# A change to a kernel

A Trainium2 kernel in raw Bass. Each change is traced through the code before it is run; then its result is given, and at the end why.

## The inputs

From the reference program:

~~~python
D_MODEL = 1024
BATCH = 1
SEQ = 512
DEPTH = 1
N_HEADS = 8
HEAD_DIM = 64
V_DIM = 2 * HEAD_DIM
QK_WIDTH = N_HEADS * 2 * HEAD_DIM
ATTN_WIDTH = N_HEADS * V_DIM
Q_BLOCK = 128
SSM_WIDTH = D_MODEL // 2
SSM_GROUP = 16
SSM_GROUPS = SSM_WIDTH // SSM_GROUP
SSM_STATE = 64
DT_MIN = 1e-3
DT_MAX = 1e-1
D_FF = 4 * D_MODEL
N_BUCKETS = 32
MAX_DISTANCE = 128
EPS = 1e-6
IN_WIDTH = 2 * QK_WIDTH + ATTN_WIDTH + SSM_WIDTH + 2 * D_MODEL
SPLITS = [QK_WIDTH, 2 * QK_WIDTH, 2 * QK_WIDTH + ATTN_WIDTH,
          2 * QK_WIDTH + ATTN_WIDTH + SSM_WIDTH,
          2 * QK_WIDTH + ATTN_WIDTH + SSM_WIDTH + D_MODEL]
kernel_name = 'hybrid_diffattn_s5_gated_block'
~~~

The reference program's inputs, by name, type and shape:

~~~text
x: float32 [1, 512, 1024]
g_mix: float32 [1, 1024]
w_in: float32 [1, 1024, 5632]
lambda_q1: float32 [1, 64]
lambda_k1: float32 [1, 64]
lambda_q2: float32 [1, 64]
lambda_k2: float32 [1, 64]
subln_g: float32 [1, 128]
rel_bias: float32 [32, 8]
ssm_a_re: float32 [1, 32, 64]
ssm_a_im: float32 [1, 32, 64]
ssm_log_dt: float32 [1, 32]
ssm_b_re: float32 [1, 32, 64, 16]
ssm_b_im: float32 [1, 32, 64, 16]
ssm_c_re: float32 [1, 32, 16, 64]
ssm_c_im: float32 [1, 32, 16, 64]
ssm_d: float32 [1, 512]
w_glu: float32 [1, 512, 2048]
w_out: float32 [1, 1024, 1024]
g_mlp: float32 [1, 1024]
w1: float32 [1, 1024, 4096]
w2: float32 [1, 4096, 1024]
g_final: float32 [1024]
~~~

## The kernel

This version passes the check below. Parts that the changes do not touch are left out, as marked.

~~~python
import math
from contextlib import ExitStack
import numpy as np
import concourse.bass as bass
from concourse import mybir
from concourse.alu_op_type import AluOpType as ALU
ACT = mybir.ActivationFunctionType
F32 = mybir.dt.float32
F32R = mybir.dt.float32r
P = 128
SEQ, D_MODEL = 512, 1024
N_HEADS, HEAD_DIM, V_DIM = 8, 64, 128
SSM_WIDTH, SSM_GROUP, SSM_GROUPS, SSM_STATE = 512, 16, 32, 64
# ... lines 14 to 18 left out
TOK = SEQ // P
KT = D_MODEL // P
UT = SSM_WIDTH // P
PAIRS = SSM_GROUPS // 2
CHUNK = 8
# ... lines 24 to 29 stand in the diff
U_BT, U_TAPS, U_DRIVE = 10, 13, 15
CHUNKS_FF, UPS, TILES = 4, 8, 4
PRODUCTS = 7
STEPS = UPS + 2 * PRODUCTS
N_UNITS = U_MLP + STEPS * CHUNKS_FF
A11, A12, A22, S1, S2, S3, S4 = range(7)
ORDER = (A11, A12, S2, S1, S3, S4, A22)
PLUS = 10
LAST_FF = CHUNKS_FF - 1
COL_Q, COL_K, COL_V, COL_U, COL_GA, COL_GS = 0, 1024, 2048, 3072, 3584, 4608
B_SCORE, B_WT, B_O, B_QK, B_Y, B_S, B_T = 0, 2, 3, 4, 5, 4, 4
def bucket_onehot():
    rel = SEQ - 1 - np.arange(BIAS_W)
# ... lines 43 to 48 left out
def build(nc, x, g_mix, w_in, lambda_q1, lambda_k1, lambda_q2, lambda_k2, subln_g, rel_bias,
# ... lines 50 to 61 left out
    def sem(name):
        return ctx.enter_context(nc.semaphore(name))
# ... lines 64 to 73 left out
    BT = sb("BT", [P, PAIRS, 2, P])
    UTc = sb("UTc", [P, PAIRS, P])
    CL = sb("CL", [P, 2, PAIRS, CHUNK + 1, SSM_GROUP])
    S = sb("S", [P, 2, PAIRS, CHUNKS])
    qT = sb("qT", [P, 2, SEQ])
    kT = sb("kT", [P, 2, SEQ])
    bias = sb("bias", [P, 2, SEQ])
# ... lines 81 to 88 left out
    cols = sb("cols", [P, 2 * KT + UT])
# ... lines 90 to 92 left out
    ms = sb("ms", [P, 3, 2, TOK])
    rstd = sb("rstd", [P, 3, TOK])
# ... lines 95 to 102 left out
    eps_t = sb("eps_t", [P, 1])
# ... lines 104 to 111 left out
    frow = sb("frow", [N_HEADS, BIAS_W], offset=pt + 20992)
# ... lines 113 to 138 left out
    gT_hi = sb("gT_hi", [P, UT, SEQ], F32R, offset=at["qT"])
    gT_lo = sb("gT_lo", [P, UT, SEQ], F32R, offset=at["bias"])
    zt = sb("zt", [P, 2, SEQ], offset=at["Pm"] + 4096)
    x2 = sb("x2", [P, TOK, D_MODEL], offset=at["BT"])
# ... lines 143 to 145 left out
    fa_hi = sb("fa_hi", [P, 7, TILES, 256], F32R, offset=at["mixA"])
    fa_lo = sb("fa_lo", [P, 7, TILES, 256], F32R, offset=at["S"])
    fr = sb("fr", [P, 2, SEQ], offset=at["mixA"] + 28672)
    diag = sb("diag", [P, TOK, P], offset=at["mixA"] + 28672)
    ones = sb("ones", [P, P], offset=at["mixA"] + 28672 + 2048)
    fs = sb("fs", [P, 2, 2, SEQ], offset=at["CL"])
    gfin = sb("gfin", [P, D_MODEL], offset=at["CL"] + 8192)
    fsum = sb("fsum", [P, 4, 256], offset=at["CL"] + 12288)
    whole = sb("whole", [P, 2, SEQ], offset=at["CL"] + 12288)
    junk = sb("junk", [P, 512], offset=at["wT"])
    rows_rstd = sb("rows_rstd", [P, SEQ], offset=at["wT"] + 2048)
    ps = ctx.enter_context(nc.psum_tensor("ps", [P, 8, 512], F32))
    g1_col, g2_col, d_col = cols[:, 0:KT], cols[:, KT:2 * KT], cols[:, 2 * KT:2 * KT + UT]
# ... lines 159 to 170 stand in the diff
    raw_in = [sem(f"raw_in{i}") for i in range(RING)]
    w_hi_done = sem("w_hi_done"); w_lo_done = sem("w_lo_done"); unit_used = sem("unit_used")
    ident_set = sem("ident_set"); tiles_set = sem("tiles_set")
    x_squared = sem("x_squared"); x_sq = sem("x_sq"); ms_sum = sem("ms_sum")
    scale_ready = sem("scale_ready"); x_rt = sem("x_rt"); x_rstd = sem("x_rstd"); x_scaled = sem("x_scaled")
    turned = sem("turned"); hT_hi_done = sem("hT_hi_done"); hT_lo_done = sem("hT_lo_done")
    u_ready = sem("u_ready"); u_copied = sem("u_copied")
    nat_ready = sem("nat_ready"); nat_copied = sem("nat_copied"); nat_added = sem("nat_added")
    gates_done = sem("gates_done"); zt_used = sem("zt_used")
    cols_turned = sem("cols_turned"); cols_copied = sem("cols_copied")
    prep = sem("prep"); lam_dots = sem("lam_dots"); args_ready = sem("args_ready")
    prm_ready = sem("prm_ready"); prm_copied = sem("prm_copied"); prep_act = sem("prep_act")
    prm_turned = sem("prm_turned")
    bb_done = sem("bb_done"); bb_spread = sem("bb_spread"); spread_set = sem("spread_set"); c_turned = sem("c_turned"); c_packed = sem("c_packed")
    u_stored = sem("u_stored"); u_loaded = sem("u_loaded"); u_paired = sem("u_paired"); ut_turned = sem("ut_turned"); ut_copied = sem("ut_copied")
    BL_done = sem("BL_done"); bt_turned = sem("bt_turned"); bt_copied = sem("bt_copied"); CL_done = sem("CL_done")
    taps_mm = sem("taps_mm"); taps_set = sem("taps_set"); taps_stored = sem("taps_stored"); toep_in = sem("toep_in")
    drive_mm = sem("drive_mm"); drive_read = sem("drive_read"); states_done = sem("states_done")
    CL_kept = sem("CL_kept"); CL_crossed = sem("CL_crossed"); S_turned = sem("S_turned")
    y_mm = sem("y_mm"); y_copied = sem("y_copied"); y_stored = sem("y_stored"); y_loaded = sem("y_loaded"); y_ordered = sem("y_ordered")
    y_turned = sem("y_turned"); gelu_done = sem("gelu_done")
# ... lines 192 to 205 left out
    def unit_source(u):
# ... lines 207 to 219 left out
        if u < U_MLP:
            return row_unit(w_out, 256 * ((u - U_OUT) % 4), 512 * ((u - U_OUT) // 4))
    NATS = 3 * 12
# ... lines 223 to 234 left out
    B11, B12, B22, B21 = (raw_pair(m) for m in range(4))
    def raw_landed(eng, c, m, down):
        if m < RING:
            eng.wait_ge(raw_in[m], 16 * (U_MLP // RING + 2 * c + down + 1))
        else:
# ... lines 240 to 259 stand in the diff
        if c < 2:
            return U_V + 4 * c + 3
        if c < 4:
            return U_GA + 4 * (c - 2) + 3
        if c < 6:
# ... lines 265 to 282 left out
    def wait_rows(eng, c, t):
        if t < TOK - 1:
            eng.wait_ge(nat_ready, (TOK - 1) * c + t + 1)
        else:
            eng.wait_ge(unit_used, last_unit(c) + 1)
    def slot_units(n):
        h, i = n // TOK, n % TOK
        if i % 2 == 0 and h < N_HEADS - 1:
# ... lines 291 to 293 left out
    def _(sp):
        for t in range(TOK):
            sp.dma_start(mixA[:, t, :], x[0, P * t:P * t + P, :]).then_inc(x_in[t], 16)
        def load_raw(u):
            if u >= RING:
                sp.wait_ge(w_lo_done, u - RING + 1)
            dst = raw[:, u % RING, :]
            src = unit_source(u)
            sp.dma_start(dst.rearrange("p (k n) -> p k n", k=src.shape[1]), src).then_inc(raw_in[u % RING], 16)
        def load_bias(h):
            if h >= 2:
                sp.wait_ge(score_read, 2 * TOK * (h - 1))
# ... lines 306 to 313 stand in the diff
                         (ssm_a_re[0].rearrange("(i two) s -> i (two s)", two=2), prm[:, 0, :]),
                         (ssm_a_im[0].rearrange("(i two) s -> i (two s)", two=2), prm[:, 1, :])):
            sp.dma_start(dst, src).then_inc(prm_in, 16)
        for src, dst in ((bass.AP(subln_g.tensor, 0, [[0, P], [1, V_DIM]]), gsub[:, :]),
                         (bass.AP(lambda_q1.tensor, 0, [[0, P], [1, HEAD_DIM]]), lamv[:, 0, 0, :]),
                         (bass.AP(lambda_k1.tensor, 0, [[0, P], [1, HEAD_DIM]]), lamv[:, 0, 1, :]),
                         (bass.AP(lambda_q2.tensor, 0, [[0, P], [1, HEAD_DIM]]), lamv[:, 1, 0, :]),
                         (bass.AP(lambda_k2.tensor, 0, [[0, P], [1, HEAD_DIM]]), lamv[:, 1, 1, :]),
# ... lines 322 to 328 left out
            sp.dma_start(dst, src).then_inc(consts_in, 16)
        def load_u():
            sp.wait_ge(u_stored, 16)
            for g2 in range(2):
                src = bass.AP(u_dram.tensor, 256 * g2, [[CHUNK * SSM_WIDTH, CHUNKS], [SSM_WIDTH, CHUNK], [1, 256]])
# ... lines 334 to 338 left out
        def load_toep():
# ... lines 340 to 342 left out
            for t in range(CHUNK):
                src = bass.AP(taps_dram.tensor, SSM_GROUP * (CHUNK - 1 - t),
                              [[row, SSM_GROUP], [SSM_GROUP * row, SSM_GROUPS], [1, P]])
                sp.dma_start(toep[SSM_GROUP * t:SSM_GROUP * t + SSM_GROUP, :, :], src).then_inc(toep_in, 16)
        def cross_cl():
            sp.wait_ge(CL_done, 2)
            sp.dma_start(CLx[64:128, 0, :, :], CL[0:64, 1, :, 1:CHUNK + 1, :].rearrange("p i t h -> p i (t h)")).then_inc(CL_crossed, 16)
            sp.dma_start(CLx[0:64, 1, :, :], CL[64:128, 0, :, 1:CHUNK + 1, :].rearrange("p i t h -> p i (t h)")).then_inc(CL_crossed, 16)
        def turn_states():
            sp.wait_ge(states_done, 2)
            for g2 in range(2):
                for ri in range(2):
                    sp.dma_start(Sx[64 * ri:64 * ri + 64, g2, :, :], S[64 * g2:64 * g2 + 64, ri, :, :]).then_inc(S_turned, 16)
        def move_y():
            sp.wait_ge(y_copied, UT)
            for g2 in range(2):
                dst = bass.AP(y_dram.tensor, 256 * g2, [[CHUNK * SSM_WIDTH, CHUNKS], [SSM_WIDTH, CHUNK], [1, 256]])
                src = y_sb[64 * g2:64 * g2 + 64, :, :, :].rearrange("p t i h -> p t (i h)")
                sp.dma_start(dst, src).then_inc(y_stored, 16)
        def load_y():
            sp.wait_ge(y_stored, 32)
# ... lines 364 to 372 stand in the diff
            if u == U_QK:
                load_bias(0)
                load_bias(1)
            if u == U_QK + 1:
# ... lines 377 to 383 left out
            if U_QK + 6 <= u < U_QK + 6 + 2 * (N_HEADS - 2) and u % 2 == 0:
                load_bias((u - U_QK - 6) // 2 + 2)
            if u == U_OUT:
                sp.wait_ge(y_mm, UT)
                for t in range(TOK):
                    sp.dma_start(x2[:, t, :], x[0, P * t:P * t + P, :]).then_inc(x_again, 16)
                sp.dma_start(gfin[:, :], bass.AP(g_final.tensor, 0, [[0, P], [1, D_MODEL]])).then_inc(gfin_in, 16)
        def load_block(m, src):
            landed = raw_in[m] if m < RING else raw2_in[m - RING]
            sp.dma_start(raw_slot(m).rearrange("p (k n) -> p k n", k=src.shape[1]), src).then_inc(landed, 16)
        for c in range(CHUNKS_FF):
            for n in range(UPS):
                if c == 0 and n < RING:
                    sp.wait_ge(w_lo_done, U_MLP + n - RING + 1)
                elif c == 0:
                    sp.wait_ge(y_turned, UT)
                else:
                    sp.wait_ge(w_sum, 4 * c)
                    sp.wait_ge(w_lo_done, product_unit(c - 1, (2, 4, 5, 6)[n // 2], n % 2) + 1)
                load_block(n, up_source(c, n))
            for m in range(UPS):
# ... lines 405 to 415 stand in the diff
    def last_half(t):
        return 1 if t < 2 else 0
    def half_cols(t, which):
        h = last_half(t) if which else 1 - last_half(t)
        return slice(512 * h, 512 * h + 512)
    def gain_rows(eng, mult, t, done):
        eng.wait_ge(plus_done, PLUS * LAST_FF + 7 + t)
        mult(xg[:, t, :], x2[:, t, half_cols(t, 1)], gfin[:, half_cols(t, 1)], ALU.mult).then_inc(done, 1)
    @block.gpsimd
    def _(pool):
        nc.gpsimd.memset(ident[:, :], 0.0).then_inc(ident_set, 1)
        nc.gpsimd.memset(eps_t[:, :], EPS).then_inc(tiles_set, 1)
# ... lines 428 to 433 left out
        for u in range(U_V):
# ... lines 435 to 441 left out
        pool.wait_ge(u_loaded, 32)
        nc.gpsimd.tensor_copy(u_pairs[:, :, :, :], u_nat[:, :, :, :].rearrange("p t i h -> p i t h")).then_inc(u_paired, 1)
        pool.wait_ge(y_loaded, 16)
        for t in range(TOK):
# ... lines 446 to 455 stand in the diff
        def col(src):
            return src.rearrange("(k p) -> k p", p=P)
        act.wait_ge(tiles_set, 2)
        nc.scalar.activation(osq[:, 0:1], eps_t[:, :], ACT.Sqrt)
        for src, dst in ((col(g_mix[0]), cols_nat[0:KT, :]), (col(g_mlp[0]), cols_nat[KT:2 * KT, :]),
                         (col(ssm_d[0]), cols_nat[2 * KT:, :])):
            act.dma_start(dst, src).then_inc(cols_in, 16)
        for t in range(TOK):
            act.wait_ge(x_in[t], 16)
            nc.scalar.activation(V[:, t, :], mixA[:, t, :], ACT.Square,
                                 accum_out=ms[:, 0, 0, t:t + 1]).then_inc(x_squared, 1)
            act.wait_ge(x_squared, t + 1)
            nc.scalar.activation(ms[:, 0, 1, t:t + 1], ms[:, 0, 0, t:t + 1], ACT.Sqrt, bias=eps_t[:, :],
                                 scale=1.0 / D_MODEL).then_inc(x_rt, 1)
        act.wait_ge(cols_turned, 1)
        nc.scalar.activation(cols[:, :], ps[:, turn_bank(0, KT - 1), 0:2 * KT + UT],
                             ACT.Identity).then_inc(cols_copied, 1)
# ... lines 473 to 489 left out
        for u in range(U_SSM, U_V):
# ... lines 491 to 498 left out
            if u == 2:
                act.wait_ge(args_ready, 3)
                nc.scalar.activation(prm[:, 6, :], prm[:, 8, :], ACT.Sin).then_inc(prep_act, 1)
                nc.scalar.activation(prm[:, 5, :], prm[:, 9, :], ACT.Sin, bias=halfpi[0:PAIRS, :],
                                     scale=-1.0).then_inc(prep_act, 1)
# ... lines 504 to 513 left out
        def copy_c():
            for ri in range(2):
                act.wait_ge(c_turned, ri + 1)
                for g2 in range(2):
                    rows = slice(64 * g2, 64 * g2 + 64)
                    src = ps[rows, 4 + ri, :].rearrange("p (t j g h) -> p (t j) g h", t=UT, g=2, h=SSM_GROUP)
                    nc.scalar.activation(c_pk[rows, ri, :, :], src[:, :, g2, :], ACT.Identity).then_inc(c_packed, 1)
        def copy_ut():
            for n in range(UT):
                act.wait_ge(ut_turned, n + 1)
                nc.scalar.activation(UTc[:, 4 * n:4 * n + 4, :].rearrange("p i c -> p (i c)"),
                                     ps[:, ut_bank(n), :], ACT.Identity).then_inc(ut_copied, 1)
        def keep_cl():
            act.wait_ge(CL_done, 2)
            for g2 in range(2):
                rows = slice(64 * g2, 64 * g2 + 64)
                nc.scalar.activation(CLx[rows, g2, :, :], CL[rows, g2, :, 1:CHUNK + 1, :].rearrange("p i t h -> p i (t h)"),
                                     ACT.Identity).then_inc(CL_kept, 1)
        def copy_bt(ri):
            for n in range(UT):
                act.wait_ge(bt_turned, UT * ri + n + 1)
                nc.scalar.activation(BT[:, 4 * n:4 * n + 4, ri, :],
                                     ps[:, B_S + n, :].rearrange("p (i s) -> p i s", i=4),
                                     ACT.Identity).then_inc(bt_copied, 1)
        for u in range(U_V, U_QK):
            split_hi(u + 2)
# ... lines 540 to 546 stand in the diff
            if u == U_BT + 1:
                copy_bt(0)
            if u == U_BT + 2:
                copy_bt(1)
            if u == U_BT + 3:
                keep_cl()
            if last:
                for t in range(TOK):
                    wait_rows(act, c, t)
                    if c < 2:
                        nc.scalar.activation(V[:, t, 512 * c:512 * c + 512], ps[:, t, :],
                                             ACT.Identity).then_inc(nat_copied, 1)
                    else:
                        if c == 2:
                            act.wait_ge(bt_turned, 2 * UT)
                        nc.scalar.activation(mixA[:, t, 512 * (c - 2):512 * (c - 1)], ps[:, t, :], ACT.Tanh,
                                             scale=0.5).then_inc(nat_copied, 1)
        def copy_qk(v):
# ... lines 565 to 572 left out
            nc.scalar.activation(dst, ps[:, qk_bank(v), :], ACT.Identity,
                                 scale=(HEAD_DIM ** -0.5 if v % 2 == 0 else 1.0)).then_inc(qk_copied, 1)
        def exps(n):
            L = P * (n % TOK + 1)
            act.wait_ge(nmax_ready, n + 1)
            for m in range(2):
                nc.scalar.activation(Pm[:, n % 2, m, 0:L], Pm[:, n % 2, m, 0:L], ACT.Exp,
                                     bias=nmx[:, n % 2, m:m + 1],
# ... lines 581 to 592 left out
        def square_o(h):
            act.wait_ge(pv_done, TOK * (h + 1))
            for i in range(TOK):
# ... lines 596 to 598 left out
                nc.scalar.activation(osq[:, :], ps[:, B_O, P * i:P * i + P], ACT.Square,
                                     scale=rinv[:, n % 8, 0:1],
                                     accum_out=ssq[:, i, h:h + 1]).then_inc(o_squared, 1)
        def gate_tanh(c, t):
            wait_rows(act, c, t)
            nc.scalar.activation(mixS[:, t, 512 * (c - 4):512 * (c - 3)], ps[:, gate_bank(c, t), :], ACT.Tanh,
                                 scale=0.5).then_inc(nat_copied, 1)
# ... lines 606 to 627 left out
        nc.scalar.activation(ssq[:, :, :], ssq[:, :, :], ACT.Sqrt, bias=eps_t[:, :],
                             scale=1.0 / V_DIM).then_inc(rsub_step, 1)
# ... lines 630 to 662 left out
        def row_stats(g, slot, half, t, before):
            if before:
                act.wait_ge(x_sq, before)
            nc.scalar.activation(junk[:, :], x2[:, t, 512 * half:512 * half + 512], ACT.Square,
                                 accum_out=ms[:, g, slot, t:t + 1]).then_inc(x_sq, 1)
        act.wait_ge(nat_added, 3 * TOK)
        for t in range(TOK):
            row_stats(1, 0, 0, t, t)
# ... lines 671 to 673 left out
        for t in range(TOK):
            row_stats(1, 1, 1, t, TOK + t)
        def step_hi(g, src):
            act.wait_ge(unit_used, U_MLP + g - RING + 1)
            nc.scalar.activation(w_hi[:, g % RING, :], src, ACT.Identity).then_inc(w_hi_done, 1)
        def up_hi(c, n):
            if c < CHUNKS_FF:
                raw_landed(act, c, n, 0)
                step_hi(STEPS * c + n, raw_slot(n))
        def product_hi(c, j, i):
            if j in (0, 1, 5):
# ... lines 685 to 691 stand in the diff
            if q >= 2:
                act.wait_ge(f_lo_done, 3 * (q - 1))
            nc.scalar.activation(fs[:, q % 2, n % 2, :], fr[:, n % 2, :], ACT.Square).then_inc(f_sq, 1)
        def f_hi(c, n):
            q, b = n // 2, (n // 2) % 2
            act.wait_ge(f_sq, UPS * c + n + 1)
            if n % 2 == 0:
                out, src = fa_hi[:, A11, q, :], fs[:, b, 0, 0:256]
            else:
                out, src = fa_hi[:, A12:A22 + 1, q, :], fs[:, b, 1, :].rearrange("p (a t) -> p a t", a=2)
            nc.scalar.activation(out, src, ACT.Identity).then_inc(f_hi_done, 1)
        def sums_hi(c, q):
            act.wait_ge(f_sum, 4 * (TILES * c + q + 1))
            nc.scalar.activation(fa_hi[:, S1:S4 + 1, q, :], fsum[:, :, :], ACT.Identity).then_inc(f_hi_done, 1)
        up_hi(0, 2)
        act.wait_ge(x_sq, 2 * TOK)
        act.wait_ge(ms_sum, 1)
        nc.scalar.activation(ms[:, 1, 1, :], ms[:, 1, 1, :], ACT.Sqrt, bias=eps_t[:, :],
                             scale=1.0 / D_MODEL).then_inc(x_rt, 1)
        up_hi(0, 3)
        act.wait_ge(rstd_spread, 1)
# ... lines 713 to 719 stand in the diff
            act.wait_ge(plus_done, PLUS * LAST_FF + 7 + t)
            row_stats(2, 1, last_half(t), t, 3 * TOK + t)
            act.wait_ge(x_sq, 3 * TOK + t + 1)
            act.wait_ge(x_rt, TOK + 2)
            nc.scalar.activation(ms[:, 2, 1, t:t + 1], ms[:, 2, 1, t:t + 1], ACT.Sqrt,
                                 bias=ms[:, 2, 0, t:t + 1], scale=1.0 / D_MODEL).then_inc(x_rt, 1)
        for c in range(CHUNKS_FF):
            for n in range(UPS):
                if n + 2 < UPS:
                    if c or n >= 2:
                        up_hi(c, n + 2)
                else:
                    product_hi(c, 0, n + 2 - UPS)
# ... lines 733 to 739 left out
            for j in range(PRODUCTS):
                if j == 0:
                    product_hi(c, 1, 0)
                    square_f(c, UPS - 1)
                    f_hi(c, UPS - 1)
                    product_hi(c, 1, 1)
                    sums_hi(c, TILES - 1)
# ... lines 747 to 769 stand in the diff
        steps = [0]
        def link(ins):
            steps[0] += 1
            ins.then_inc(prep, 1)
        def settle():
            dve.wait_ge(prep, steps[0])
        TT, TS, STT = nc.vector.tensor_tensor, nc.vector.tensor_scalar, nc.vector.scalar_tensor_tensor
        def turn_lo(g, k, gain):
            dve.wait_ge(hT_hi_done, KT * g + k + 1)
            src, hi = ps[:, turn_bank(g, k), :], hT_hi[:, k, :].bitcast(F32)
            if gain is None:
                ins = TT(hT_lo[:, k, :], src, hi, ALU.subtract)
            else:
                ins = STT(out=hT_lo[:, k, :], in0=src, scalar=gain[:, k:k + 1], in1=hi,
                          op0=ALU.mult, op1=ALU.subtract)
            ins.then_inc(hT_lo_done, 1)
        for t in range(TOK):
            dve.wait_ge(x_rt, t + 1)
            nc.vector.reciprocal(rstd[:, 0, t:t + 1], ms[:, 0, 1, t:t + 1]).then_inc(x_rstd, 1)
            dve.wait_ge(x_rstd, t + 1)
            TS(mixA[:, t, :], mixA[:, t, :], rstd[:, 0, t:t + 1], None, ALU.mult).then_inc(x_scaled, 1)
# ... lines 791 to 831 left out
        link(STT(out=prow(RED), in0=prow(TURNS), scalar=-C1, in1=prow(TH), op0=ALU.mult, op1=ALU.add))
        settle()
        link(STT(out=prow(RED), in0=prow(TURNS), scalar=-C2, in1=prow(RED), op0=ALU.mult, op1=ALU.add))
        settle()
        link(STT(out=prow(RED), in0=prow(TURNS), scalar=-C3, in1=prow(RED), op0=ALU.mult, op1=ALU.add))
# ... lines 837 to 839 left out
        STT(out=prow(ABS), in0=prow(RED), scalar=-1.0, in1=prow(RED), op0=ALU.mult,
            op1=ALU.max).then_inc(args_ready, 1)
# ... lines 842 to 928 left out
        for ri in range(2):
            for g2 in range(2):
                rows, cols = slice(64 * g2, 64 * g2 + 64), slice(16 * g2, 16 * g2 + 16)
# ... lines 932 to 950 left out
        STT(out=CL[:, 1, :, :, :], in0=CL[:, 1, :, :, :], scalar=-1.0, in1=cl_t[:, :, :, :],
            op0=ALU.mult, op1=ALU.subtract).then_inc(CL_done, 2)
# ... lines 953 to 1015 left out
        for k, (src, e) in enumerate(((in_re, er), (in_im, ei), (in_im, er), (in_re, ei))):
# ... lines 1017 to 1038 left out
        TT(S[:, 1, :, 1:], chunks(t[1]), chunks(t[3]), ALU.add).then_inc(states_done, 1)
        def gate_a(c):
            for t in range(TOK):
                dve.wait_ge(nat_copied, TOK * (2 + c) + t + 1)
                g = mixA[:, t, 512 * c:512 * c + 512].rearrange("p (h v) -> p h v", v=V_DIM)
                STT(out=g, in0=g, scalar=1.0, in1=gsub[:, :].unsqueeze(1).to_broadcast([P, 4, V_DIM]),
                    op0=ALU.add, op1=ALU.mult).then_inc(gates_done, 1)
        split_lo_to(U_QK + 2)
        gate_a(0)
        split_lo_to(U_QK + 3)
        gate_a(1)
        split_lo_to(U_QK + 4)
        def pre(n):
# ... lines 1052 to 1058 stand in the diff
                nc.vector.tensor_tensor_reduce(
                    out=Pm[:, n % 2, m, 0:L], in0=ps[:, B_SCORE + m, 0:L],
                    in1=bias[:, h % 2, SEQ - L:SEQ], scale=1.0, scalar=-3e38,
                    op0=ALU.add, op1=ALU.max, accum_out=mx[:, n % 2, m:m + 1]).then_inc(score_read, 1)
            dve.wait_ge(score_read, 2 * n + 2)
            TS(nmx[:, n % 2, :], mx[:, n % 2, :], -1.0, None, ALU.mult).then_inc(nmax_ready, 1)
        def post(n):
# ... lines 1066 to 1069 left out
            STT(out=cfac[:, n % 2, :], in0=rinv[:, n % 8, 1:2], scalar=sums[:, n % 2, 0:1], in1=nlam[:, 0:1],
                op0=ALU.mult, op1=ALU.mult).then_inc(att_step, 1)
            dve.wait_ge(att_step, 3 * n + 2)
            STT(out=Pm[:, n % 2, 0, 0:L], in0=Pm[:, n % 2, 1, 0:L], scalar=cfac[:, n % 2, :],
                in1=Pm[:, n % 2, 0, 0:L], op0=ALU.mult, op1=ALU.add).then_inc(att_step, 1)
# ... lines 1075 to 1105 left out
        for half in range(2):
            cols = slice(512 * half, 512 * half + 512)
# ... lines 1108 to 1140 left out
        def add_chunk(c, index):
            for t in range(TOK):
                wait_rows(dve, c, t)
                cols = slice(512 * (c % 2), 512 * (c % 2) + 512)
                TT(x2[:, t, cols], x2[:, t, cols], ps[:, t, :], ALU.add).then_inc(nat_added, 1)
# ... lines 1146 to 1153 left out
            turn_lo(2, k, g2_col)
        def step_lo(g, src):
            dve.wait_ge(w_hi_done, U_MLP + g + 1)
            TT(w_lo[:, g % RING, :], src, w_hi[:, g % RING, :].bitcast(F32), ALU.subtract).then_inc(w_lo_done, 1)
        def up_lo(c, n):
# ... lines 1159 to 1165 stand in the diff
            STT(out=fr[:, n % 2, :], in0=ps[:, up_bank(c, n), :], scalar=0.0, in1=rows_rstd[:, :],
                op0=ALU.max, op1=ALU.mult).then_inc(f_relu, 1)
        def f_lo(c, n):
            q, b = n // 2, (n // 2) % 2
            if n % 2 == 0:
                op, src = slice(A11, A11 + 1), fs[:, b, 0:1, 0:256]
            else:
                op, src = slice(A12, A22 + 1), fs[:, b, 1, :].rearrange("p (a t) -> p a t", a=2)
            dve.wait_ge(f_hi_done, 3 * (TILES * c + q) + n % 2 + 1)
            TT(fa_lo[:, op, q, :], src, fa_hi[:, op, q, :].bitcast(F32), ALU.subtract).then_inc(f_lo_done, 1)
        def sums_f(c, q):
            b, done = q % 2, 4 * (TILES * c + q)
            a11, a21, a12, a22 = (fs[:, b, x, 256 * t:256 * t + 256] for x, t in ((0, 0), (0, 1), (1, 0), (1, 1)))
            s1, s2, s3, s4 = (fsum[:, k, :] for k in range(4))
            dve.wait_ge(f_sq, UPS * c + 2 * q + 2)
            dve.wait_ge(f_lo_done, 3 * (TILES * c + q))
            TT(s1, a21, a22, ALU.add).then_inc(f_sum, 1)
            TT(s3, a11, a21, ALU.subtract).then_inc(f_sum, 1)
            dve.wait_ge(f_sum, done + 1)
            TT(s2, s1, a11, ALU.subtract).then_inc(f_sum, 1)
            dve.wait_ge(f_sum, done + 3)
# ... lines 1187 to 1195 left out
        def sum_t3(c):
            for m in (4, 5):
                raw_landed(dve, c, m, 1)
            dve.wait_ge(w_sum, 4 * c + 1)
            TT(B12, B22, B12, ALU.subtract).then_inc(w_sum, 1)
        def sum_t2(c):
            dve.wait_ge(w_sum, 4 * c + 2)
            dve.wait_ge(w_lo_done, product_unit(c, 0, 1) + 1)
            TT(B11, B12, B11, ALU.add).then_inc(w_sum, 1)
        def sum_t4(c):
            dve.wait_ge(w_sum, 4 * c + 3)
            dve.wait_ge(w_lo_done, product_unit(c, 1, 1) + 1)
            TT(B21, B21, B11, ALU.subtract).then_inc(w_sum, 1)
        def plus(c, j, t, row, side, before):
            product_done(dve, c, j, t)
            dve.wait_ge(plus_done, max(0, before))
            cols = slice(512 * side, 512 * side + 512)
            TT(x2[:, row, cols], x2[:, row, cols], ps[:, product_bank(c, j, t), :], ALU.add).then_inc(plus_done, 1)
        def plus_p2(c):
            for t in range(2):
                plus(c, 1, t, t, 0, PLUS * (c - 1) + 1 + t)
        def plus_p5(c):
# ... lines 1218 to 1269 stand in the diff
                dve.wait_ge(rows_gained, 1)
            else:
                dve.wait_ge(last_gained, 1)
            TS(x2[:, t, half_cols(t, 1)], xg[:, t, :], rstd[:, 2, t:t + 1], None, ALU.mult).then_inc(out_ready_hi, 1)
        up_lo(0, 2)
        dve.wait_ge(x_sq, 2 * TOK)
        TT(ms[:, 1, 1, :], ms[:, 1, 0, :], ms[:, 1, 1, :], ALU.add).then_inc(ms_sum, 1)
# ... lines 1277 to 1279 left out
        dve.wait_ge(x_rt, TOK + 1)
        nc.vector.reciprocal(rstd2[:, :], ms[:, 1, 1, :]).then_inc(scale_ready, 1)
# ... lines 1282 to 1287 left out
        for c in range(CHUNKS_FF):
            for n in range(UPS):
# ... lines 1290 to 1297 left out
                else:
                    product_lo(c, 0, n + 2 - UPS)
# ... lines 1300 to 1313 left out
                    sum_t2(c)
            relu_f(c, UPS - 1)
            product_lo(c, 1, 0)
            f_lo(c, UPS - 1)
            product_lo(c, 1, 1)
# ... lines 1319 to 1327 stand in the diff
                        up_lo(c + 1, i)
# ... lines 1329 to 1354 stand in the diff
    @block.tensor
    def _(pe):
        def mm3(dst, a_hi, a_lo, b_hi, b_lo, start, stop):
            nc.tensor.matmul(dst, a_hi, b_hi, start=start, stop=False)
# ... lines 1359 to 1669 left out
        def up(c, n):
# ... lines 1671 to 1680 left out
            for k in range(KT):
                if c == 0 and n == 0:
                    if k == 4:
                        turn(2, range(4, 8), x2, nat_added, 4 * TOK)
# ... lines 1685 to 1689 left out
        def product(c, j):
            op = ORDER[j]
            pe.wait_ge(f_lo_done, 3 * TILES * c + (10, 11, 12, 12, 12, 12, 12)[j])
            for t in range(2):
                bank, rows = product_bank(c, j, t), slice(P * t, P * t + P)
                if c == 0 and j in (0, 2, 4):
                    if j == 0:
                        pe.wait_ge(f_relu, 3 + t)
                    elif j == 2:
                        pe.wait_ge(rows_rstd_set, 1)
                    else:
                        pe.wait_ge(hT_lo_done, 2 * KT + t + 1)
                if j == 1:
# ... lines 1703 to 1714 stand in the diff
                        pe.wait_ge(w_lo_done, u + 1)
                    for k2 in range(2):
                        q, w = 2 * i + k2, slice(512 * k2, 512 * k2 + 512)
                        ends = j in (1, 3, 5, 6) or c == LAST_FF
                        begins = q == 0 and (j in (1, 3, 5, 6) or c == 0)
                        mm = mm3(ps[:, bank, :], fa_hi[:, op, q, rows], fa_lo[:, op, q, rows],
                                 w_hi[:, u % RING, w], w_lo[:, u % RING, w], begins, ends and q == TILES - 1)
                    if t == 1:
                        unit_done(mm)
                if t == 0:
                    mm.then_inc(nat_ready, 1)
        for c in range(CHUNKS_FF):
            for n in range(UPS):
                up(c, n)
# ... lines 1729 to 1735 stand in the diff
        'w_glu', 'w_out', 'g_mlp', 'w1', 'w2', 'g_final']
def kernel(**inputs):
    import concourse.bacc as bacc
    from concourse.bass_utils import run_bass_kernel_spmd
    nc = bacc.Bacc("TRN2", target_bir_lowering=False, num_devices=1)
# ... lines 1741 to 1743 left out
    for name, a in given.items():
        arrays[f"in_{name}"] = a
        ap = nc.dram_tensor(f"in_{name}", a.shape, mybir.dt.from_np(a.dtype), kind="ExternalInput").ap()
        args.append(ap[0] if name in ("w_in", "w_glu", "w_out", "w1", "w2") else ap)
    out = nc.dram_tensor("out", (1, SEQ, D_MODEL), F32, kind="ExternalOutput").ap()
# ... lines 1749 to 1751 left out
~~~

## The check

Each version is built for the chip and then run in the instruction-level simulator with its race detector on. The run must end, and the outputs must be finite and agree with the reference within bounds. A version can fail by a data race, a semaphore race, a deadlock, NaN or inf, wrong values, a read of memory that it has not written, or a refusal by the build. The simulator fills memory that was never written with NaN and refuses most reads of bytes that still belong to an earlier tile. The race detector takes semaphore waits and drains, with what follows from them, as order. Queue order serves between TensorE's matmuls and transposes, except in the row-tile case below; on another engine it does not order a compute instruction's write after an earlier compute instruction's read, whatever the distance. It also counts as data races, when nothing orders them, two engines on one PSUM bank and 32-partition quadrant, reads included; two matmuls from different row tiles of one tiling mode into one bank and quadrant; and two Pool instructions in which different Q7 cores both read or both write the same 16 partitions, the cores being counted from each operand's start partition. A wait on an engine's compute instruction covers its earlier compute instructions. Most reads of SBUF or PSUM bytes last written under another tensor's name are refused, padding included.

## Change 1, to the kernel above

~~~diff
--- before.py
+++ after.py
@@ -24,6 +24,7 @@
 CHUNKS = SEQ // CHUNK
 TAPS = 2 * CHUNK - 1
 BIAS_W = 640
+SKEW = 32
 BLOCKS = N_HEADS * TOK
 RING = 4
 U_SSM, U_V, U_GA, U_QK, U_GS, U_GLU, U_OUT, U_MLP = 0, 4, 12, 20, 36, 44, 52, 60
@@ -159,12 +160,13 @@
     u_dram = nc.dram_tensor("u_dram", [SEQ, SSM_WIDTH], F32, kind="Internal").ap()
     y_dram = nc.dram_tensor("y_dram", [SEQ, SSM_WIDTH], F32, kind="Internal").ap()
     taps_dram = nc.dram_tensor("taps_dram", [SSM_WIDTH, TAPS * SSM_GROUP], F32, kind="Internal").ap()
-    frow_dram = nc.dram_tensor("frow_dram", [N_HEADS, P, BIAS_W], F32, kind="Internal").ap()
+    frow_dram = nc.dram_tensor("frow_dram", [N_HEADS, SKEW, BIAS_W], F32, kind="Internal").ap()
     x_in = [sem(f"x_in{t}") for t in range(TOK)]; cols_in = sem("cols_in"); x_again = sem("x_again")
     out_stored = sem("out_stored")
     raw2_in = [sem(f"raw2_in{i}") for i in range(RING)]
     diag_set = sem("diag_set"); rstd_spread = sem("rstd_spread"); rows_rstd_set = sem("rows_rstd_set")
-    f_sum = sem("f_sum"); w_sum = sem("w_sum"); plus_done = sem("plus_done"); joined = sem("joined"); out_rows = sem("out_rows"); whole_set = sem("whole_set")
+    f_sum = sem("f_sum"); w_sum = sem("w_sum"); plus_done = sem("plus_done"); whole_set = sem("whole_set"); p1_joined = sem("p1_joined"); p6_joined = sem("p6_joined")
+    c12_joined = sem("c12_joined"); p7_joined = sem("p7_joined"); c22_joined = sem("c22_joined"); c21_joined = sem("c21_joined")
     consts_in = sem("consts_in"); prm_in = sem("prm_in"); gfin_in = sem("gfin_in")
     frow_out = sem("frow_out"); frow_done = sem("frow_done"); frow_mm = sem("frow_mm")
     bias_in = [sem(f"bias_in{i}") for i in range(2)]
@@ -240,20 +242,22 @@
             eng.wait_ge(raw2_in[m - RING], 16 * (2 * c + down + 1))
     def up_unit(c, n):
         return U_MLP + STEPS * c + n
+    def turn_of(c, j):
+        return 7 - j if c == LAST_FF and j in (3, 4) else j
     def product_unit(c, j, i):
-        return U_MLP + STEPS * c + UPS + 2 * j + i
+        return U_MLP + STEPS * c + UPS + 2 * turn_of(c, j) + i
     def product_raw(j, i):
         return (raw_slot(i), raw_slot(6 + i), raw_slot(i), T1_w[:, i, :], raw_slot(2 + i), raw_slot(4 + i),
                 raw_slot(6 + i))[j]
     def up_bank(c, n):
         return (6, 7, 0, 1, 6, 7, 6, 7)[n] if c == 0 else 6 + n % 2
     def product_bank(c, j, t):
-        if c == LAST_FF and j == 6:
-            return t
+        if c == LAST_FF and j >= 5:
+            return 2 * (j - 5) + t
         return (0, 6, 2, 6, 4, 6, 6)[j] + t
     def product_done(eng, c, j, t):
         if t == 0:
-            eng.wait_ge(nat_ready, NATS + PRODUCTS * c + j + 1)
+            eng.wait_ge(nat_ready, NATS + PRODUCTS * c + turn_of(c, j) + 1)
         else:
             eng.wait_ge(unit_used, product_unit(c, j, 1) + 1)
     def last_unit(c):
@@ -306,8 +310,9 @@
             else:
                 sp.wait_ge(taps_mm, 1)
                 sp.wait_ge(frow_done, 16)
-            src = bass.AP(frow_dram.tensor, h * P * BIAS_W + P - 1, [[BIAS_W - 1, P], [1, SEQ]])
-            sp.dma_start(bias[:, h % 2, :], src).then_inc(bias_in[h % 2], 16)
+            for p0 in range(0, P, SKEW):
+                src = bass.AP(frow_dram.tensor, h * SKEW * BIAS_W + P - 1 - p0, [[BIAS_W - 1, SKEW], [1, SEQ]])
+                sp.dma_start(bias[p0:p0 + SKEW, h % 2, :], src).then_inc(bias_in[h % 2], 16)
         for u in range(RING):
             load_raw(u)
         for src, dst in ((ssm_log_dt[0].rearrange("(i two) -> i two", two=2), dtt[:, 0, :]),
@@ -364,9 +369,9 @@
             sp.dma_start(y_nat[:, :, :], y_dram.rearrange("(t p) n -> p t n", p=P)).then_inc(y_loaded, 16)
         for u in range(RING, U_MLP):
             load_raw(u)
-            if u == U_V + 4:
+            if u == U_V + 5:
                 load_u()
-            if u == U_DRIVE:
+            if u == U_DRIVE + 1:
                 cross_cl()
             if u == U_QK - 1:
                 store_taps()
@@ -405,11 +410,8 @@
                 sp.wait_ge(w_lo_done, up_unit(c, m) + 1)
                 load_block(m, down_source(c, m))
         for t in range(TOK):
-            if t < 2:
-                sp.wait_ge(out_rows, 2 * t + 2)
-            else:
-                sp.wait_ge(out_ready, t - 1)
-                sp.wait_ge(out_ready_hi, t - 1)
+            sp.wait_ge(out_ready, t + 1)
+            sp.wait_ge(out_ready_hi, t + 1)
             sp.dma_start(out[0, P * t:P * t + P, :], x2[:, t, :]).then_inc(out_stored, 16)
         sp.wait_ge(out_stored, 16 * TOK)
     N_PRM, N_CONST, N_COLS = 3, 13, 3
@@ -446,10 +448,19 @@
             nc.gpsimd.tensor_copy(y_rows[:, t, :, :, :].rearrange("p i g h -> p g i h"),
                                   y_nat[:, t, :].rearrange("p (g i h) -> p g i h", g=2, i=PAIRS)).then_inc(y_ordered, 1)
         pool.wait_ge(gfin_in, 16)
-        for t in range(2, TOK):
+        def gain_first(t):
             pool.wait_ge(x_sq, 2 * TOK + t + 1)
             nc.gpsimd.tensor_tensor(x2[:, t, half_cols(t, 0)], x2[:, t, half_cols(t, 0)], gfin[:, half_cols(t, 0)],
                                     ALU.mult).then_inc(gained, 1)
+        for t in range(2):
+            gain_first(t)
+        for t in range(2):
+            pool.wait_ge(p7_joined, t + 1)
+            pool.wait_ge(plus_done, PLUS * (LAST_FF - 1) + 9 + t)
+            nc.gpsimd.tensor_tensor(x2[:, 2 + t, 0:512], x2[:, 2 + t, 0:512], whole[:, t, :],
+                                    ALU.add).then_inc(c21_joined, 1)
+        for t in range(2, TOK):
+            gain_first(t)
         gain_rows(pool, nc.gpsimd.tensor_tensor, 2, rows_gained)
     @block.scalar
     def _(act):
@@ -540,7 +551,7 @@
             c, last = (u - U_V) // 4, (u - U_V) % 4 == 3
             if u == U_V + 2:
                 act.wait_ge(frow_out, 2)
-                act.dma_start(frow_dram, frow[:, :].unsqueeze(1).to_broadcast([N_HEADS, P, BIAS_W])).then_inc(frow_done, 16)
+                act.dma_start(frow_dram, frow[:, :].unsqueeze(1).to_broadcast([N_HEADS, SKEW, BIAS_W])).then_inc(frow_done, 16)
                 copy_c()
             if u == U_V + 4:
                 copy_ut()
@@ -685,7 +696,7 @@
                 raw_landed(act, c, (0, 6, None, None, None, 4)[j] + i, 1)
             else:
                 act.wait_ge(w_sum, 4 * c + {2: 3, 3: 1, 4: 2, 6: 4}[j])
-            step_hi(STEPS * c + UPS + 2 * j + i, product_raw(j, i))
+            step_hi(product_unit(c, j, i) - U_MLP, product_raw(j, i))
         def square_f(c, n):
             q = TILES * c + n // 2
             act.wait_ge(f_relu, UPS * c + n + 1)
@@ -713,7 +724,7 @@
         nc.scalar.activation(rows_rstd[:, :], ps[:, 2, :], ACT.Identity).then_inc(rows_rstd_set, 1)
         def scale_out(t):
             act.wait_ge(x_rstd, TOK + t + 1)
-            act.wait_ge(gained, t - 1)
+            act.wait_ge(gained, t + 1)
             nc.scalar.activation(x2[:, t, half_cols(t, 0)], x2[:, t, half_cols(t, 0)], ACT.Identity,
                                  scale=rstd[:, 2, t:t + 1]).then_inc(out_ready, 1)
         def last_stats(t):
@@ -747,23 +758,32 @@
                     continue
                 for i in range(2):
                     if j + 1 < PRODUCTS:
-                        product_hi(c, j + 1, i)
+                        product_hi(c, turn_of(c, j + 1), i)
                     else:
                         up_hi(c + 1, i)
+                if c == LAST_FF and j == 2:
+                    act.wait_ge(f_lo_done, 3 * TILES * CHUNKS_FF)
+                    for t in range(2):
+                        product_done(act, c, 0, t)
+                        nc.scalar.activation(whole[:, t, :], ps[:, t, :], ACT.Identity).then_inc(whole_set, 1)
                 if c == LAST_FF and j == 4:
-                    act.wait_ge(joined, 2)
+                    act.wait_ge(p1_joined, 2)
                     for t in range(2):
                         row_stats(2, 0, 0, t, 2 * TOK + t)
-        for t in range(2, TOK):
-            act.wait_ge(joined, 6 + 3 * (t - 2) + 3)
-            row_stats(2, 0, 1, t, 2 * TOK + t)
-        act.wait_ge(x_sq, 3 * TOK)
-        nc.scalar.activation(ms[:, 2, 0, :], ms[:, 2, 0, :], ACT.Identity, bias=eps_t[:, :],
-                             scale=1.0 / D_MODEL).then_inc(x_rt, 1)
-        for t in range(TOK):
-            last_stats(t)
-            if t == 3:
-                scale_out(2)
+                if c == LAST_FF and j == 5:
+                    for t in range(2, TOK):
+                        act.wait_ge(plus_done, PLUS * LAST_FF + 1 + t)
+                        row_stats(2, 0, 1, t, 2 * TOK + t)
+                    act.wait_ge(x_sq, 3 * TOK)
+                    nc.scalar.activation(ms[:, 2, 0, :], ms[:, 2, 0, :], ACT.Identity, bias=eps_t[:, :],
+                                         scale=1.0 / D_MODEL).then_inc(x_rt, 1)
+        last_stats(0)
+        last_stats(1)
+        scale_out(0)
+        last_stats(2)
+        scale_out(1)
+        scale_out(2)
+        last_stats(3)
         scale_out(3)
     @block.vector
     def _(dve):
@@ -1052,7 +1072,7 @@
             h, i = n // TOK, n % TOK
             L = P * (i + 1)
             dve.wait_ge(score_ready, n + 1)
-            dve.wait_ge(bias_in[h % 2], 16 * (h // 2 + 1))
+            dve.wait_ge(bias_in[h % 2], 16 * (P // SKEW) * (h // 2 + 1))
             if n >= 2:
                 dve.wait_ge(wT_ready, n - 1)
             for m in range(2):
@@ -1159,7 +1179,7 @@
             if c < CHUNKS_FF:
                 step_lo(STEPS * c + n, raw_slot(n))
         def product_lo(c, j, i):
-            step_lo(STEPS * c + UPS + 2 * j + i, product_raw(j, i))
+            step_lo(product_unit(c, j, i) - U_MLP, product_raw(j, i))
         def relu_f(c, n):
             dve.wait_ge(unit_used, up_unit(c, n) + 1)
             dve.wait_ge(f_sq, max(0, UPS * c + n - 1))
@@ -1218,52 +1238,48 @@
             for t in range(2):
                 plus(c, 3, t, t, 1, PLUS * (c - 1) + 7 + t)
                 plus(c, 3, t, 2 + t, 1, PLUS * (c - 1) + 4 + 2 * t)
+        def last_p5(side):
+            for t in range(2):
+                dve.wait_ge(c12_joined if side == 0 else c22_joined, t + 1)
+                plus(LAST_FF, 3, t, 2 * side + t, 1, 0)
         def plus_p3(c, t):
-            if c == LAST_FF:
-                dve.wait_ge(joined, 5 + t)
-            plus(c, 5, t, t, 1, PLUS * c + 3 + 2 * t)
+            plus(c, 5, t, t, 1, PLUS * c + (5 + t if c == LAST_FF else 3 + 2 * t))
         def plus_p4(c, t):
             if c == LAST_FF:
-                dve.wait_ge(joined, 8 + 3 * t)
+                dve.wait_ge(c21_joined, t + 1)
             plus(c, 6, t, 2 + t, 0, PLUS * (c - 1) + 9 + t)
-        def join(out, a, b):
-            TT(out, a, b, ALU.add).then_inc(joined, 1)
         def join_p1():
             for t in range(2):
                 product_done(dve, LAST_FF, 0, t)
                 dve.wait_ge(plus_done, PLUS * LAST_FF + 1 + t)
-                join(x2[:, t, 0:512], x2[:, t, 0:512], ps[:, t, :])
+                TT(x2[:, t, 0:512], x2[:, t, 0:512], ps[:, t, :], ALU.add).then_inc(p1_joined, 1)
         def join_p6():
             for t in range(2):
-                dve.wait_ge(f_lo_done, 3 * TILES * CHUNKS_FF)
                 product_done(dve, LAST_FF, 2, t)
-                nc.vector.tensor_copy(whole[:, t, :], ps[:, t, :]).then_inc(whole_set, 1)
+                dve.wait_ge(whole_set, t + 1)
+                TT(whole[:, t, :], whole[:, t, :], ps[:, 2 + t, :], ALU.add).then_inc(p6_joined, 1)
             for t in range(2):
-                dve.wait_ge(whole_set, t + 1)
-                join(whole[:, t, :], whole[:, t, :], ps[:, 2 + t, :])
-            for t in range(2):
-                dve.wait_ge(joined, 3 + t)
-                dve.wait_ge(plus_done, PLUS * LAST_FF + 3 + 2 * t)
-                join(x2[:, t, 512:1024], x2[:, t, 512:1024], whole[:, t, :])
+                dve.wait_ge(p6_joined, t + 1)
+                dve.wait_ge(plus_done, PLUS * (LAST_FF - 1) + 7 + t)
+                TT(x2[:, t, 512:1024], x2[:, t, 512:1024], whole[:, t, :], ALU.add).then_inc(c12_joined, 1)
         def join_p7():
             for t in range(2):
                 product_done(dve, LAST_FF, 4, t)
-                dve.wait_ge(joined, 5 + t)
-                join(whole[:, t, :], whole[:, t, :], ps[:, 4 + t, :])
-                dve.wait_ge(joined, 7 + 3 * t)
-                dve.wait_ge(plus_done, PLUS * LAST_FF + 4 + 2 * t)
-                join(x2[:, 2 + t, 0:512], x2[:, 2 + t, 0:512], whole[:, t, :])
-                join(x2[:, 2 + t, 512:1024], x2[:, 2 + t, 512:1024], whole[:, t, :])
+                dve.wait_ge(c12_joined, t + 1)
+                TT(whole[:, t, :], whole[:, t, :], ps[:, 4 + t, :], ALU.add).then_inc(p7_joined, 1)
+            for t in range(2):
+                dve.wait_ge(p7_joined, t + 1)
+                dve.wait_ge(plus_done, PLUS * (LAST_FF - 1) + 4 + 2 * t)
+                TT(x2[:, 2 + t, 512:1024], x2[:, 2 + t, 512:1024], whole[:, t, :], ALU.add).then_inc(c22_joined, 1)
         def row_rstd(t):
             dve.wait_ge(x_rt, TOK + 2 + t + 1)
             nc.vector.reciprocal(rstd[:, 2, t:t + 1], ms[:, 2, 1, t:t + 1]).then_inc(x_rstd, 1)
             dve.wait_ge(x_rstd, TOK + t + 1)
         def finish_row(t):
             row_rstd(t)
-            for which in range(2):
-                cols = half_cols(t, which)
-                STT(out=x2[:, t, cols], in0=x2[:, t, cols], scalar=rstd[:, 2, t:t + 1], in1=gfin[:, cols],
-                    op0=ALU.mult, op1=ALU.mult).then_inc(out_rows, 1)
+            cols = half_cols(t, 1)
+            STT(out=x2[:, t, cols], in0=x2[:, t, cols], scalar=rstd[:, 2, t:t + 1], in1=gfin[:, cols],
+                op0=ALU.mult, op1=ALU.mult).then_inc(out_ready_hi, 1)
         def norm_out(t):
             row_rstd(t)
             if t < TOK - 1:
@@ -1319,9 +1335,11 @@
             sums_f(c, TILES - 1)
             sums_lo(c, TILES - 1)
             for j in range(1, PRODUCTS):
+                if c == LAST_FF and j == 5:
+                    last_p5(1)
                 for i in range(2):
                     if j + 1 < PRODUCTS:
-                        product_lo(c, j + 1, i)
+                        product_lo(c, turn_of(c, j + 1), i)
                     else:
                         if i == 0 and c < LAST_FF:
                             plus_p3(c, 1)
@@ -1329,26 +1347,28 @@
                 if j == 2:
                     plus_p2(c)
                     sum_t4(c)
-                if j == 3 and c == LAST_FF:
-                    join_p1()
-                if j == 4:
-                    plus_p5(c)
-                    if c == LAST_FF:
+                if c < LAST_FF:
+                    if j == 4:
+                        plus_p5(c)
+                    if j == 5:
+                        plus_p3(c, 0)
+                    if j == 6:
+                        plus_p4(c, 0)
+                else:
+                    if j == 3:
+                        join_p1()
                         join_p6()
-                if j == 5:
-                    if c == LAST_FF:
+                    if j == 4:
                         join_p7()
-                    else:
-                        plus_p3(c, 0)
-                if j == 6 and c < LAST_FF:
-                    plus_p4(c, 0)
+                    if j == 5:
+                        last_p5(0)
         for t in range(2):
             plus_p3(LAST_FF, t)
         dve.wait_ge(gfin_in, 16)
+        plus_p4(LAST_FF, 0)
         for t in range(2):
             finish_row(t)
-        for t in range(2):
-            plus_p4(LAST_FF, t)
+        plus_p4(LAST_FF, 1)
         gain_rows(dve, TT, TOK - 1, last_gained)
         for t in range(2, TOK):
             norm_out(t)
@@ -1703,12 +1723,15 @@
                     pe.wait_ge(f_relu, UPS * c + 7 + t)
                 elif j == 3:
                     pe.wait_ge(plus_done, PLUS * c + 1 + t)
+                elif j == 5 and c < LAST_FF:
+                    pe.wait_ge(plus_done, PLUS * c + 4 + 2 * t)
                 elif j == 5:
-                    pe.wait_ge(plus_done, PLUS * c + 4 + 2 * t)
+                    pe.wait_ge(p1_joined, t + 1)
+                    pe.wait_ge(whole_set, t + 1)
                 elif j == 6 and c < LAST_FF:
                     pe.wait_ge(plus_done, PLUS * c + 7 + t)
                 elif j == 6:
-                    pe.wait_ge(joined, 3 + t)
+                    pe.wait_ge(p6_joined, t + 1)
                 for i in range(2):
                     u = product_unit(c, j, i)
                     if t == 0:
@@ -1729,7 +1752,7 @@
                 if c == 0 and n == 1:
                     spread_rstd()
             for j in range(PRODUCTS):
-                product(c, j)
+                product(c, turn_of(c, j))
     ctx.close()
 _INS = ['x', 'g_mix', 'w_in', 'lambda_q1', 'lambda_k1', 'lambda_q2', 'lambda_k2', 'subln_g', 'rel_bias',
         'ssm_a_re', 'ssm_a_im', 'ssm_log_dt', 'ssm_b_re', 'ssm_b_im', 'ssm_c_re', 'ssm_c_im', 'ssm_d',
~~~

### Trace

1. Hunks in order.
   - `SKEW = 32`: new constant.
   - `frow_dram` shrinks to [8, 32, 640]. `joined` and `out_rows` go; six `*_joined` semaphores come.
   - `turn_of` swaps places 3 and 4 in the last chunk. `product_unit` and `product_done` follow it. Last-chunk products 5 and 6 go to banks 0/1 and 2/3.
   - `load_bias`: four DMAs of 32 partitions.
   - `load_u` and `cross_cl`: one unit later on SP.
   - Output stores wait on `out_ready` and `out_ready_hi` for all rows.
   - Pool: gains for rows 0 and 1, and the C21 join.
   - ACT: smaller `frow` broadcast, units by `product_unit`, copy of banks 0/1 to `whole`, moved row statistics, new tail order.
   - DVE: bias wait, reordered joins and tail. PE: new waits for j 5 and 6, and new order.

2. Does the skewed read hit the same values? For p = p0+q the address is `h*32*640 + 127 - p0 + 639q + s`, which is row q, column 127-p+s. At p=0 the columns run 127..638; at p0=96, q=31 they run 0..511. Both stay inside row q of 640, and the 32 copies are identical. The broadcast writes all 32 rows.

3. Bias counts: each head adds 4*16 = 64 to `bias_in[h % 2]`, and DVE waits `16 * (P // SKEW) * (h // 2 + 1)`, so 64 for h=0, 128 for h=2 and 256 for h=7. Could increments of two heads mix? `load_bias(h)` first waits `score_read, 2 * TOK * (h - 1)`: at h=2 that is 8, all of head 0, whose reads followed its full 64. No mixing.

4. SP moves: `load_u` now follows `load_raw(9)`, which needs `w_lo_done` 6, where it followed `load_raw(8)`, needing 5. `cross_cl` follows `load_raw(16)`, needing 13. A hang would need the lo split of unit 5 or 12 to depend on `u_loaded` or `CL_crossed`. ACT issues `split_hi(10)` ahead of `copy_ut()`, far past unit 5. SP also issues one more load before each block, so it starves the others less. The DVE and PE lines between are left out; nothing printed forms a cycle.

5. Units in the last chunk (c=3): PE order is j = 0,1,2,4,3,5,6. `product_unit` gives j=4 place 3 and j=3 place 4. ACT at j=2 runs `product_hi(3, 4, i)` with g at place 3, then at j=3 `product_hi(3, 3, i)`. DVE uses the same `turn_of(c, j + 1)`. So `w_hi_done`, `w_lo_done`, `unit_used` and `nat_ready` rise in place order, and `product_done` uses the same place. Sources: j=4 waits w_sum 4c+2, j=3 4c+1; both sums are issued before these splits. SP refills only consult chunk c-1, at most 2, which is not swapped.

6. Could `T1_w`, now read after `whole` is written, share its bytes? `whole` is exactly `fsum`'s 4096 bytes. T1 (w_sum 1) precedes T2, issued before `sums_f(c, TILES - 1)` writes `fsum`, and T1 is read after that in every chunk. Sharing would already break it.

7. ACT writes `whole` over `fsum`. It first waits `f_lo_done` 48, i.e. 3 per tile for 16 tiles, the last being DVE's `sums_lo`, which subtracts ACT's hi part and so follows the `sums_hi` read. All prior accesses are covered. `whole` is written under its own name before any read.

8. PSUM banks 0/1: ACT copies `ps[:, t, :]` and DVE's `join_p1` reads the same bank. Read against read still collides, and `join_p1` has no `whole_set` wait. Is there an order? ACT issues the copies at j=2, then `product_hi` of place 4 at j=3. DVE at j=3 runs `product_lo` of place 4 first, whose `dve.wait_ge(w_hi_done, U_MLP + g + 1)` waits on those later ACT instructions, and a wait on an ACT compute instruction covers its earlier compute instructions. Only then comes `join_p1`. The two are ordered.

9. PE reuse of banks, which the Trainium skill says must be guarded per bank and quadrant:
   - j=5 into bank t waits `p1_joined` t+1 and `whole_set` t+1, both readers.
   - j=6 into 2+t waits `p6_joined` t+1, the one reader.
   - j=3 into 6+t waits plus_done 31+t, which is P2's read.
   - `begins` holds for j 3, 5 and 6, so old sums are cleared. Product 4 keeps bank 4+t and its accumulation.

10. `plus_done` in the last chunk: P2 31, 32; `last_p5(1)` 33, 34; `last_p5(0)` 35, 36; P3 37, 38; P4 39, 40. Users, beside PE's in step 9: `join_p1` waits 31+t; ACT rows 2,3 wait 31+t = 33, 34; P3 waits 35+t; `last_stats(t)` waits 37..40; `gain_rows` waits 39 and 40. Each is the add to that row and half.

11. Join dependencies: C12 waits 27+t (chunk 2's P3), C22 24+2t (its P5), Pool's C21 29+t (its P4). `last_p5` has before 0 but waits `c12_joined` or `c22_joined`. `p7_joined` follows `c12_joined`, so `whole` is not overwritten under C12's read. P4 waits `c21_joined`. Algebra: C12 = P1+P6+P5+P3, C21 = P1+P6+P7+P4, C22 = P1+P6+P7+P5. The sums are kept.

12. Pool: `gain_first(0)` waits x_sq 9, row 0's half 0 statistic after `p1_joined` 2. Rows 2,3 wait 11, 12. `gained` runs 1..4, matching `scale_out`'s t+1. All its operands are SBUF, legal for Pool, and each of its instructions starts at partition 0.

13. Hang search in the tail. ACT: stats 0, 1, scale 0 (x_rstd 5), stats 2 (plus_done 39), scale 1, scale 2 (x_rstd 7), stats 3, scale 3. DVE: P3, P4(0), finish 0 and 1, P4(1), gain 3, norm 2 (x_rt 9, from stats 2), norm 3 (x_rt 10). Scale 2 needs only norm 2's reciprocal, which needs stats 2. Pool gives `rows_gained` after 39. No cycle. At j=5 ACT issues `product_hi(6)` before waiting 33, and DVE issues `last_p5(1)` before `product_lo(6)`, needing only PE place 4.

14. Output: each row needs half 0 from `scale_out` and half 1 from `finish_row` for rows 0,1; for rows 2,3 the halves change places. `out_ready_hi` comes only from DVE, 1..4 in row order; `out_ready` only from ACT. `finish_row` overwrites half 1 after x_rt 7+t, past ACT's read. The `xg` placement is left out; its writes keep their earlier guards of 39 and 40.

15. Weighing: every changed count matches and no wait cycle appears. The riskiest new access is ACT's read of banks 0/1 beside DVE's `join_p1`, closed by `dve.wait_ge(w_hi_done, U_MLP + g + 1)` in `step_lo`. Remaining doubt lies in unseen lines around `xg` and the SP moves. The forecast is a pass.

Verdict before the run: it passes the check (chance of passing: 88 in 100).

### Result

The version passed the check. It also gave the right result on a Trainium2 chip.

## Why change 1 passed

A near version failed with a data race:

~~~text
RaceCondition: Single-core race (core 0)
WRITE(w_lo_54) without proper synchronization with prior op READ(w_lo_54) which is PE instruction #3350, but this WRITE is only synchronized with PE instructions through #3348.
Prior Instruction I-7557 :  PE Matmult out=[dt.float32@ps_set+2048:[[4096, 128], [1, 512]]] in=[dt.float32r@w_lo_54_set:[[4096, 128], [1, 512]], dt.float32r@fa_hi_129_set+5120:[[7168, 128], [1, 128]]] start_tensor_calc=False stop_tensor_calc=False tile_size=(128, 128) tile_position=(0, 0) 
[cut]
~~~

From that version to this one:

~~~diff
--- before.py
+++ after.py
@@ -697,5 +697,5 @@
             else:
                 act.wait_ge(w_sum, 4 * c + {2: 3, 3: 1, 4: 2, 6: 4}[j])
-            step_hi(STEPS * c + UPS + 2 * j + i, product_raw(j, i))
+            step_hi(product_unit(c, j, i) - U_MLP, product_raw(j, i))
         def square_f(c, n):
             q = TILES * c + n // 2
@@ -1180,5 +1180,5 @@
                 step_lo(STEPS * c + n, raw_slot(n))
         def product_lo(c, j, i):
-            step_lo(STEPS * c + UPS + 2 * j + i, product_raw(j, i))
+            step_lo(product_unit(c, j, i) - U_MLP, product_raw(j, i))
         def relu_f(c, n):
             dve.wait_ge(unit_used, up_unit(c, n) + 1)
~~~

The place most easily broken is the numbering of weight units once the last chunk swaps products 3 and 4. In `product`, `product_unit` picks PE's slot as `u % RING`, so the staging side must use the same place. `step_hi(product_unit(c, j, i) - U_MLP, ...)` and the matching `step_lo` do so: for c=3, i=0, product 4 is g=80 (slot 0) and product 3 is g=82 (slot 2). Before writing slot 2, ACT waits for `unit_used` 139, and DVE's lo write follows through `w_hi_done` 143.

The near version kept `STEPS * c + UPS + 2 * j + i` there. It staged product 4 first as g=82 and product 3 next as g=80, while PE still read product 4 from slot 0. The reported read fits that: counted in elements, `ps` +2048 is bank 4 and `fa_hi` +5120 is index 5, S3 at q=0, which is product 4; `w_lo` carries no offset, so slot 0. The writing instruction is cut; it is likely DVE's lo split of product 3. Its wait for `w_hi_done` 141, and ACT's for `unit_used` 137, do not cover PE's read of unit 140.

The deciding rule is the code's: slot and wait must come from the number PE consumes by. The message shows what its breach gives. Wrong weights in product 4 there would follow too (not run separately).

The trace in hindsight. Step 5 decided it: it puts ACT, DVE and PE on one place order. Three asides are too wide. Step 5, "SP refills only consult chunk c-1": the down loads wait on `up_unit(c, m)`, the current chunk; only the `w_sum` and `product_unit` waits are of c-1. Step 13, "needing only PE place 4": `last_p5(1)` also waits for `c22_joined`, issued earlier in `join_p7`. Step 13, "Scale 2 needs only norm 2's reciprocal": `scale_out(2)` also waits for `gained` 3, from Pool's `gain_first(2)`. None of them alters the result. Step 4 rested partly on left-out lines, step 7 on the unprinted `sums_lo`, step 6 on an inference about where `T1_w` lies, step 14 on the unprinted `xg`. The pass settles the doubts about the SP moves and `xg` in the simulator; the separate run on a chip gave the right result.

To carry over. When a change reorders products that share a ring of staged weights, check that every stage's slot index and wait count come from the same consumption number that the matmuls use.
